# Weight stream moved in two-unit DMAs with a separate split stage, constants re-homed to another pool, gate one-hots built eight tokens at a time

A Trainium2 kernel in Tile, reviewed for correctness before it was run.

## The reference

~~~python
import jax, jax.numpy as jnp
from jax import lax
import numpy as np
D_MODEL = 2048
BATCH = 1
SEQ = 512
DEPTH = 1
MIX_WIDTH = D_MODEL
ATTN_WIDTH = MIX_WIDTH // 2
REC_WIDTH = MIX_WIDTH - ATTN_WIDTH
N_ATTN_HEADS = 8
V_HEAD_DIM = ATTN_WIDTH // N_ATTN_HEADS
QK_NOPE_DIM = 128
QK_ROPE_DIM = 64
QK_HEAD_DIM = QK_NOPE_DIM + QK_ROPE_DIM
Q_LORA_RANK = 512
KV_LORA_RANK = 256
ROPE_THETA = 10000.0
Q_BLOCK = 128
N_REC_HEADS = 8
REC_HEAD_DIM = REC_WIDTH // N_REC_HEADS
CONV_WIDTH = 4
LRU_C = 8.0
N_PEER_HEADS = 8
PEER_TOPK = 16
N_KEYS = 128
N_EXPERTS = N_KEYS * N_KEYS
PEER_QUERY_DIM = 256
PEER_HALF = PEER_QUERY_DIM // 2
TOKEN_CHUNK = 128
EPS = 1e-6
OFF_CQ = 0
OFF_CKV = OFF_CQ + Q_LORA_RANK
OFF_KR = OFF_CKV + KV_LORA_RANK
OFF_XR = OFF_KR + QK_ROPE_DIM
OFF_YG = OFF_XR + REC_WIDTH
IN_COLS = OFF_YG + REC_WIDTH
kernel_name = "hymba_mla_rglru_peer_layer"
def rms_norm(t, g):
    tf = t.astype(jnp.float32)
    y = tf * lax.rsqrt(jnp.mean(tf * tf, axis=-1, keepdims=True) + EPS)
    return (y * g.astype(jnp.float32)).astype(t.dtype)
def rope_tables(positions):
    half = QK_ROPE_DIM // 2
    inv_freq = ROPE_THETA ** (-jnp.arange(half, dtype=jnp.float32) / half)
    ang = positions.astype(jnp.float32)[..., None] * inv_freq
    return jnp.cos(ang), jnp.sin(ang)
def apply_rope(t, cos, sin):
    tf = t.astype(jnp.float32)
    t1, t2 = jnp.split(tf, 2, axis=-1)
    out = jnp.concatenate([t1 * cos - t2 * sin, t1 * sin + t2 * cos], axis=-1)
    return out.astype(t.dtype)
def causal_block_attention(q, k, v):
    S = q.shape[2]
    scale = QK_HEAD_DIM ** -0.5
    diag = jnp.tril(jnp.ones((Q_BLOCK, Q_BLOCK), dtype=bool))
    outs = []
    for blk in range(S // Q_BLOCK):
        start = blk * Q_BLOCK
        end = start + Q_BLOCK
        s = jnp.einsum('bhqd,bhkd->bhqk', q[:, :, start:end], k[:, :, :end],
                       preferred_element_type=jnp.float32) * scale
        mask = jnp.concatenate([jnp.ones((Q_BLOCK, start), dtype=bool), diag], axis=1)
        p = jax.nn.softmax(jnp.where(mask, s, -jnp.inf), axis=-1).astype(v.dtype)
        outs.append(jnp.einsum('bhqk,bhkd->bhqd', p, v[:, :, :end]))
    return jnp.concatenate(outs, axis=2)
def mla_group(c_q, c_kv, k_rope, cos, sin, q_norm_g, w_uq, kv_norm_g, w_ukv, q_head_g, k_head_g):
    B, S, _ = c_q.shape
    q = (rms_norm(c_q, q_norm_g) @ w_uq).reshape(B, S, N_ATTN_HEADS, QK_HEAD_DIM)
    kv = (rms_norm(c_kv, kv_norm_g) @ w_ukv).reshape(B, S, N_ATTN_HEADS, QK_NOPE_DIM + V_HEAD_DIM)
    k_nope, v = kv[..., :QK_NOPE_DIM], kv[..., QK_NOPE_DIM:]
    k_r = jnp.broadcast_to(k_rope[:, :, None, :], (B, S, N_ATTN_HEADS, QK_ROPE_DIM))
    k = jnp.concatenate([k_nope, k_r], axis=-1)
    q = rms_norm(q, q_head_g)
    k = rms_norm(k, k_head_g)
    c, s = cos[:, :, None, :], sin[:, :, None, :]
    q = jnp.concatenate([q[..., :QK_NOPE_DIM], apply_rope(q[..., QK_NOPE_DIM:], c, s)], axis=-1)
    k = jnp.concatenate([k[..., :QK_NOPE_DIM], apply_rope(k[..., QK_NOPE_DIM:], c, s)], axis=-1)
    o = causal_block_attention(q.transpose(0, 2, 1, 3), k.transpose(0, 2, 1, 3), v.transpose(0, 2, 1, 3))
    return o.transpose(0, 2, 1, 3).reshape(B, S, ATTN_WIDTH)
def _lin_combine(e1, e2):
    a1, b1 = e1
    a2, b2 = e2
    return a1 * a2, a2 * b1 + b2
def rglru_group(x_rec, y_gate, conv_w, conv_b, w_rg, b_rg, w_ig, b_ig, lam):
    B, S, W = x_rec.shape
    xp = jnp.pad(x_rec, ((0, 0), (CONV_WIDTH - 1, 0), (0, 0)))
    xc = conv_b + sum(xp[:, j:j + S] * conv_w[j] for j in range(CONV_WIDTH))
    xh = xc.reshape(B, S, N_REC_HEADS, REC_HEAD_DIM)
    r = jax.nn.sigmoid((jnp.einsum('bshi,hij->bshj', xh, w_rg).reshape(B, S, W) + b_rg).astype(jnp.float32))
    i = jax.nn.sigmoid((jnp.einsum('bshi,hij->bshj', xh, w_ig).reshape(B, S, W) + b_ig).astype(jnp.float32))
    log_a = -LRU_C * r * jax.nn.softplus(-lam.astype(jnp.float32))
    a = jnp.exp(log_a)
    mult = jnp.sqrt(-jnp.expm1(2.0 * log_a))
    b = mult * i * xc.astype(jnp.float32)
    _, h = lax.associative_scan(_lin_combine, (a, b), axis=1)
    out = jax.nn.gelu(y_gate.astype(jnp.float32), approximate=False) * h
    return out.astype(x_rec.dtype)
def peer_ffn(xn, w_q, keys1, keys2, u_tab, v_tab):
    B, S, D = xn.shape
    xt = xn.reshape((B * S) // TOKEN_CHUNK, TOKEN_CHUNK, D)
    def chunk(xc):
        q = (xc @ w_q).reshape(TOKEN_CHUNK, N_PEER_HEADS, 2, PEER_HALF).astype(jnp.float32)
        s1 = jnp.einsum('chd,hnd->chn', q[:, :, 0], keys1.astype(jnp.float32))
        s2 = jnp.einsum('chd,hnd->chn', q[:, :, 1], keys2.astype(jnp.float32))
        v1, i1 = lax.top_k(s1, PEER_TOPK)
        v2, i2 = lax.top_k(s2, PEER_TOPK)
        cand = (v1[..., :, None] + v2[..., None, :]).reshape(TOKEN_CHUNK, N_PEER_HEADS, PEER_TOPK * PEER_TOPK)
        top, pos = lax.top_k(cand, PEER_TOPK)
        e = (jnp.take_along_axis(i1, pos // PEER_TOPK, axis=-1) * N_KEYS
             + jnp.take_along_axis(i2, pos % PEER_TOPK, axis=-1))
        g = jax.nn.softmax(top, axis=-1)
        ug = jnp.take(u_tab, e, axis=0)
        act = jax.nn.gelu(jnp.einsum('chkd,cd->chk', ug, xc).astype(jnp.float32), approximate=False)
        vg = jnp.take(v_tab, e, axis=0)
        return jnp.einsum('chk,chkd->cd', (g * act).astype(xc.dtype), vg)
    return lax.map(chunk, xt).reshape(B, S, D)
def setup_inputs(seed: int = 0) -> dict:
    key = jax.random.key(seed)
    ks = jax.random.split(key, 32)
    L, D = DEPTH, D_MODEL
    f32 = jnp.float32
    def nrm(k, shape, scale):
        return jax.random.normal(k, shape, f32) * scale
    def gain(k, n):
        return 1.0 + 0.05 * jax.random.normal(k, (L, n), f32)
    x = jax.random.normal(ks[0], (BATCH, SEQ, D), f32)
    start = jax.random.randint(ks[1], (BATCH, 1), 0, 4096, dtype=jnp.int32)
    positions = start + jnp.arange(SEQ, dtype=jnp.int32)[None, :]
    ac = jax.random.uniform(ks[2], (L, REC_WIDTH), f32, 0.9, 0.999)
    a0 = ac ** (1.0 / LRU_C)
    lru_lambda = jnp.log(a0) - jnp.log1p(-a0)
    return {
        "x": x,
        "positions": positions,
        "mix_norm_g": gain(ks[3], D),
        "w_in": nrm(ks[4], (L, D, IN_COLS), D ** -0.5),
        "q_norm_g": gain(ks[5], Q_LORA_RANK),
        "w_uq": nrm(ks[6], (L, Q_LORA_RANK, N_ATTN_HEADS * QK_HEAD_DIM), Q_LORA_RANK ** -0.5),
        "kv_norm_g": gain(ks[7], KV_LORA_RANK),
        "w_ukv": nrm(ks[8], (L, KV_LORA_RANK, N_ATTN_HEADS * (QK_NOPE_DIM + V_HEAD_DIM)), KV_LORA_RANK ** -0.5),
        "q_head_norm_g": gain(ks[9], QK_HEAD_DIM),
        "k_head_norm_g": gain(ks[10], QK_HEAD_DIM),
        "conv_w": nrm(ks[11], (L, CONV_WIDTH, REC_WIDTH), CONV_WIDTH ** -0.5),
        "conv_b": nrm(ks[12], (L, REC_WIDTH), 0.01),
        "w_rgate": nrm(ks[13], (L, N_REC_HEADS, REC_HEAD_DIM, REC_HEAD_DIM), REC_HEAD_DIM ** -0.5),
        "b_rgate": nrm(ks[14], (L, REC_WIDTH), 0.1),
        "w_igate": nrm(ks[15], (L, N_REC_HEADS, REC_HEAD_DIM, REC_HEAD_DIM), REC_HEAD_DIM ** -0.5),
        "b_igate": nrm(ks[16], (L, REC_WIDTH), 0.1),
        "lru_lambda": lru_lambda,
        "attn_out_norm_g": gain(ks[17], ATTN_WIDTH),
        "rec_out_norm_g": gain(ks[18], REC_WIDTH),
        "w_out": nrm(ks[19], (L, MIX_WIDTH, D), MIX_WIDTH ** -0.5),
        "ffn_norm_g": gain(ks[20], D),
        "peer_w_q": nrm(ks[21], (L, D, N_PEER_HEADS * PEER_QUERY_DIM), D ** -0.5),
        "peer_keys_1": nrm(ks[22], (L, N_PEER_HEADS, N_KEYS, PEER_HALF), PEER_HALF ** -0.5),
        "peer_keys_2": nrm(ks[23], (L, N_PEER_HEADS, N_KEYS, PEER_HALF), PEER_HALF ** -0.5),
        "peer_u": nrm(ks[24], (L, N_EXPERTS, D), D ** -0.5),
        "peer_v": nrm(ks[25], (L, N_EXPERTS, D), (N_PEER_HEADS * PEER_TOPK) ** -0.5),
    }
def reference(x, positions, mix_norm_g, w_in, q_norm_g, w_uq, kv_norm_g, w_ukv, q_head_norm_g,
              k_head_norm_g, conv_w, conv_b, w_rgate, b_rgate, w_igate, b_igate, lru_lambda,
              attn_out_norm_g, rec_out_norm_g, w_out, ffn_norm_g, peer_w_q, peer_keys_1,
              peer_keys_2, peer_u, peer_v):
    cos, sin = rope_tables(positions)
    for l in range(DEPTH):
        h = rms_norm(x, mix_norm_g[l])
        proj = h @ w_in[l]
        c_q = proj[..., OFF_CQ:OFF_CKV]
        c_kv = proj[..., OFF_CKV:OFF_KR]
        k_rope = proj[..., OFF_KR:OFF_XR]
        x_rec = proj[..., OFF_XR:OFF_YG]
        y_gate = proj[..., OFF_YG:IN_COLS]
        attn = mla_group(c_q, c_kv, k_rope, cos, sin, q_norm_g[l], w_uq[l], kv_norm_g[l], w_ukv[l],
                         q_head_norm_g[l], k_head_norm_g[l])
        rec = rglru_group(x_rec, y_gate, conv_w[l], conv_b[l], w_rgate[l], b_rgate[l], w_igate[l],
                          b_igate[l], lru_lambda[l])
        mixed = jnp.concatenate([rms_norm(attn, attn_out_norm_g[l]), rms_norm(rec, rec_out_norm_g[l])], axis=-1)
        x = x + mixed @ w_out[l]
        x = x + peer_ffn(rms_norm(x, ffn_norm_g[l]), peer_w_q[l], peer_keys_1[l], peer_keys_2[l],
                         peer_u[l], peer_v[l])
    return x
_drawn_inputs = setup_inputs
def setup_inputs(seed=0):
    import zlib
    import numpy as np
    out = dict(_drawn_inputs(seed))
    spreads = {}
    factors = {'b_rgate': 4.958, 'b_igate': 2.925, 'ffn_norm_g': 7.413}
    for name, (base, spread) in spreads.items():
        noise = np.random.default_rng([zlib.crc32(name.encode()), seed]).standard_normal(out[name].shape)
        drawn = base * np.exp(spread * noise) if base else spread * noise
        out[name] = __import__('jax').numpy.asarray(drawn.astype(out[name].dtype))
    for name, factor in factors.items():
        out[name] = (out[name] * factor).astype(out[name].dtype)
    return out
~~~

## The kernel before

This version passed the check below.

Parts that the change does not touch are left out, as marked.

~~~python
import math
import numpy as np
import concourse.bass as bass
import concourse.tile as tile
from concourse import mybir
F32 = mybir.dt.float32
F32R = mybir.dt.float32r
BF = mybir.dt.bfloat16
I32 = mybir.dt.int32
U32 = mybir.dt.uint32
AF = mybir.ActivationFunctionType
OP = mybir.AluOpType
AX = mybir.AxisListType
PSUM = bass.MemoryType.PSUM
DRAM = bass.MemoryType.DRAM
S, D = 512, 2048
KT = D // 128
EPS = 1e-6
NTT = S // 128
NBLK = 128
GRP = 4
TD = S - 128
PARK = 44
C_MIX, C_QN, C_KVN, C_QHN, C_QHR, C_KHN, C_KHR = 0, 16, 20, 22, 23, 24, 25
C_CW, C_CB, C_BR, C_BI, C_LAM, C_GA, C_GB = 26, 58, 66, 74, 82, 90, 98
C_FG = 106
NVEC = 122
K_ID, K_PERM, K_SEL, K_SELR, K_SELK, K_IOTA, K_INVF, K_SGN, K_I16 = 0, 128, 256, 271, 286, 294, 422, 423, 424
NCST = 440
def body(tc, nc, d, dbg=None):
    v, s, g, pe, sy = nc.vector, nc.scalar, nc.gpsimd, nc.tensor, nc.sync
    stop = d.get("stop")
    stk = []
    def pool(name, bufs=1, **kw):
        cm = tc.tile_pool(name=name, bufs=bufs, **kw)
        p = cm.__enter__()
        stk.append((p, cm))
        return p
    def close(p):
        i = [q is p for q, _ in stk].index(True)
        cm = stk.pop(i)[1]
        cm.__exit__(None, None, None)
    cp = pool("const")
    base = pool("base")
    accp = pool("acc")
    acc = accp.tile([128, NTT, D], F32, name="acc")
    pp = pool("psum", bufs=8, space=PSUM)
    def bank():
        return pp.tile([128, 512], F32, name="ps")
    vec = cp.tile([128, NVEC], F32, name="vec")
    sy.dma_start(vec, d["vec"])
    cst = cp.tile([128, NCST], F32, name="cst")
    ident = cst[:, K_ID:K_ID + 128]
    ones = cp.tile([128, 128], F32, name="ones")
    v.memset(ones, 1.0)
    identb = cp.tile([128, 128], BF, name="identb")
    maskb = cp.tile([128, 128], BF, name="maskb")
    def col(c):
        return vec[:, c:c + 1]
    order = []
    for m in range(6):
        order += [("win", m, 0), ("win", m, 1)]
    order.append(("wkr",))
    for h in range(8):
        order += [("win", 6 + h, 0), ("win", 6 + h, 1), ("win", 14 + h, 0), ("win", 14 + h, 1)]
    for hb in range(2):
        order += [("wv", hb)] + [("wuq", hb, u) for u in range(3)] + [("wuk", hb)]
        order += [("wo", dc, 4 + u) for dc in (2 * hb, 2 * hb + 1) for u in range(4)]
    order += [("wo", dc, u) for dc in range(4) for u in range(4)]
    order += [("wq", m, 0, u) for m in range(16) for u in range(2)]
    order = [(k[0], k[1], k[3]) if k[0] == "wq" else k for k in order]
    JOBS = [("S", b) for b in range(PARK)]
    for gi in range(PARK // GRP, NBLK // GRP + 1):
        for i in range(GRP):
            if gi < NBLK // GRP:
                JOBS.append(("S", gi * GRP + i))
            if gi > PARK // GRP:
                JOBS.append(("V", gi - 1, i))
    for gi in range(PARK // GRP):
        for i in range(4):
            JOBS.append(("V", gi, i))
    for j in JOBS:
        if j[0] == "S":
            order += [("ud", j[1], 0), ("ud", j[1], 1)]
        else:
            order += [("vd", j[1], j[2], 0), ("vd", j[1], j[2], 1)]
    pools = [base]
    live = {id(base): 0}
    limit = [0]
    ready, nxt, used, last = {}, [0], [0], [None]
    def unit_src(key):
        if key[0] in ("win", "wq"):
            return d[key[0]][key[1], :, key[2]]
        a = d[key[0]]
        for i in key[1:]:
            a = a[i]
        return a
    def emit_next():
        ps = pools if nxt[0] < limit[0] else pools[:1]
        ps = [p for p in ps if live[id(p)] < 2]
        if nxt[0] >= len(order) or not ps:
            return False
        key = order[nxt[0]]
        nxt[0] += 1
        p = min(ps, key=lambda p: live[id(p)])
        live[id(p)] += 1
        raw = p.tile([128, 1024], F32, name="raw", bufs=2)
        sy.dma_start(raw, unit_src(key))
        hi = p.tile([128, 1024], F32R, name="hi", bufs=2)
        lo = p.tile([128, 1024], F32R, name="lo", bufs=2)
        s.activation(hi, raw, AF.Copy)
        v.tensor_tensor(lo, raw, hi.bitcast(F32), op=OP.subtract)
        ready[key] = (hi, lo, p)
        return True
    def need(*key):
        assert order[used[0]] == key, (order[used[0]], key)
        if last[0] is not None:
            live[id(last[0])] -= 1
        while emit_next():
            pass
        used[0] += 1
        hi, lo, last[0] = ready.pop(key)
        return hi, lo
    def open_extra(name, until):
        p = pool(name)
        pools.append(p)
        live[id(p)] = 0
        limit[0] = order.index(until) if until else len(order)
        return p
    def close_extra(p):
        pools.remove(p)
        assert all(r[2] is not p for r in ready.values())
        if last[0] is p:
            last[0] = None
        close(p)
    def mm3(out, ah, al, bh, bl, start, stop):
        pe.matmul(out, ah, bh, start=start, stop=False)
        pe.matmul(out, ah, bl, start=False, stop=False)
        pe.matmul(out, al, bh, start=False, stop=stop)
    def rsqrt(out, ssq, n, tmp):
        v.tensor_scalar(tmp, ssq, 1.0 / n, EPS, op0=OP.mult, op1=OP.add)
        s.activation(tmp, tmp, AF.Sqrt)
        v.reciprocal(out, tmp)
    MBp = pool("MB")
    MBH = MBp.tile([128, 8, S], F32R, name="MBH")
    MBL = MBp.tile([128, 8, S], F32R, name="MBL")
    sqB = MBp.tile([128, S], F32, name="sqB")
    xbig = pool("xbig")
    XH = xbig.tile([128, KT, S], F32R, name="XH")
    XL = xbig.tile([128, KT, S], F32R, name="XL")
    ex = open_extra("ex0", ("wv", 0))
    xp = pool("xp")
    sl = acc.rearrange("p t (a c) -> p (t a) c", c=512)
    craw, kr, rb = sl[:, 0:6, :], sl[:, 6, :], sl[:, 7, :]
    for i in range(8):
        raw = xp.tile([128, 1024], F32, name="xs", bufs=2)
        sy.dma_start(raw, d["xT"][:, 2 * i:2 * i + 2, :])
        for j in range(2):
            k = 2 * i + j
            xs = raw[:, j * 512:(j + 1) * 512]
            s.activation(XH[:, k, :], xs, AF.Copy, scale=col(C_MIX + k))
            v.scalar_tensor_tensor(XL[:, k, :], xs, col(C_MIX + k), XH[:, k, :].bitcast(F32),
                                   op0=OP.mult, op1=OP.subtract)
        if i in (0, 1):
            emit_next()
    sy.dma_start(cst, d["cst"])
    v.tensor_copy(identb, ident)
    jp = xp.tile([128, 128], F32, name="jp")
    g.iota(jp, pattern=[[1, 128]], base=0, channel_multiplier=-1, allow_small_or_imprecise_dtypes=True)
    v.tensor_scalar(maskb, jp, 0.0, -1e30, op0=OP.is_gt, op1=OP.mult)
    def proj(m):
        ps = bank()
        for hf in range(2):
            hi, lo = need("win", m, hf)
            for k in range(8):
                kk = hf * 8 + k
                mm3(ps, hi[:, k * 128:(k + 1) * 128], lo[:, k * 128:(k + 1) * 128], XH[:, kk, :], XL[:, kk, :],
                    kk == 0, kk == KT - 1)
        return ps
    ssx = xp.tile([128, 2 * NTT], F32, name="ssx")
    pj = []
    for m in range(5):
        pj.append(proj(m))
        if m < 4:
            for j in range(2):
                raw = xp.tile([128, 1024], F32, name="xs", bufs=2)
                sy.dma_start(raw, d["xn"][m * 128:(m + 1) * 128, j * 1024:(j + 1) * 1024])
                s.activation(raw, raw, AF.Square, accum_out=ssx[:, 2 * m + j:2 * m + j + 1])
    rx = xp.tile([128, NTT], F32, name="rx")
    rt = xp.tile([128, NTT], F32, name="rt")
    v.tensor_reduce(rt, ssx.rearrange("p (t j) -> p t j", j=2), axis=AX.X, op=OP.add)
    rsqrt(rx, rt, D, rt)
    pj.append(proj(5))
    pb = bank()
    for t in range(NTT):
        pe.matmul(pb[:, t * 128:(t + 1) * 128], rx[:, t:t + 1].to_broadcast([128, 128]), ident,
                  start=True, stop=True)
    v.tensor_copy(rb, pb)
    for m in range(6):
        v.tensor_tensor(craw[:, m, :], pj[m], rb, op=OP.mult)
    krp = bank()
    hi, lo = need("wkr")
    for k in range(KT):
        mm3(krp[:64], hi[:, k * 64:(k + 1) * 64], lo[:, k * 64:(k + 1) * 64], XH[:, k, :], XL[:, k, :],
            k == 0, k == KT - 1)
    v.tensor_tensor(kr[:64], krp[:64], rb[:64], op=OP.mult)
    krd = pool("krd", space=DRAM)
    krb = krd.tile([64, S], F32, name="krb")
    sy.dma_start(krb, kr[:64])
    lam = vec[:, C_LAM:C_LAM + 8]
    lt = xp.tile([128, 8, 8], F32, name="lt")
# ... lines 212 to 224 left out
    spn = cp.tile([128, 8], F32, name="spn")
    spp = cp.tile([128, 8], F32, name="spp")
# ... lines 227 to 230 left out
    def rec_in(hp, mid):
        xpad = xp.tile([128, 2, S + 3], F32, name="xpad", bufs=1)
        v.memset(xpad[:, :, 0:3], 0.0)
        yg = sl[:, 6:8, :] if hp == 3 else xp.tile([128, 2, S], F32, name="yg", bufs=1)
        wg = xp.tile([128, 4, 128], F32, name="wg", bufs=2)
        sy.dma_start(wg, d["wg"][:, hp])
        pgs = []
        for i in range(2):
# ... lines 239 to 245 left out
            py = proj(14 + h)
            pr, pi = bank(), bank()
            pe.matmul(pr, wg[:, 2 * i, :], xc[:, i, :], start=True, stop=True)
            pe.matmul(pi, wg[:, 2 * i + 1, :], xc[:, i, :], start=True, stop=True)
            pgs.append((pr, pi))
            v.tensor_tensor(yg[:, i, :], py, rb, op=OP.mult)
            if i == 0:
                mid()
        return pgs, yg
    def rec_out(hp, pgs, yg):
        for i in range(2):
# ... lines 257 to 270 left out
        for i in range(2):
            h = 2 * hp + i
            v.tensor_tensor_scan(xc[:, i, :], ga[:, i, :], gi[:, i, :], 0.0, op0=OP.mult, op1=OP.add)
            v.tensor_tensor(xc[:, i, :], xc[:, i, :], yg[:, i, :], op=OP.mult)
            s.activation(MBH[:, h, :], xc[:, i, :], AF.Copy, scale=col(C_GB + h))
            v.scalar_tensor_tensor(MBL[:, h, :], xc[:, i, :], col(C_GB + h), MBH[:, h, :].bitcast(F32),
                                   op0=OP.mult, op1=OP.subtract)
            if h == 0:
                s.activation(sqB, xc[:, i, :], AF.Square)
            else:
                s.activation(th[:, i, :], xc[:, i, :], AF.Square)
                g.tensor_tensor(sqB, sqB, th[:, i, :], op=OP.add)
    def low_sums():
        for lo_, n in ((0, 4), (4, 2)):
            cs = xp.tile([128, 1024], F32, name="xs", bufs=2)[:, :S]
            s.activation(cs, craw[:, lo_, :], AF.Square)
            for i in range(1, n):
                sq = xp.tile([128, S], F32, name="yg2", bufs=2)
                s.activation(sq, craw[:, lo_ + i, :], AF.Square)
                g.tensor_tensor(cs, cs, sq, op=OP.add)
            css.append(cs)
    def low_norm(lo_, n, cb, j):
        ps = bank()
        pe.matmul(ps, ones, css[j], start=True, stop=True)
        rc2 = xp.tile([128, S], F32, name="yg2", bufs=2)
        rsqrt(css[j], ps, 128 * n, rc2)
        for i in range(n):
            c = craw[:, lo_ + i, :]
            v.scalar_tensor_tensor(c, c, col(cb + i), css[j], op0=OP.mult, op1=OP.mult)
    mids = [low_sums, lambda: low_norm(0, 4, C_QN, 0), lambda: low_norm(4, 2, C_KVN, 1), lambda: None]
# ... lines 301 to 308 left out
    CAH = cap.tile([128, 10, S], F32R, name="CAH")
    CAL = cap.tile([128, 10, S], F32R, name="CAL")
    for i in range(6):
        s.activation(CAH[:, i, :], craw[:, i, :], AF.Copy)
        v.tensor_tensor(CAL[:, i, :], craw[:, i, :], CAH[:, i, :].bitcast(F32), op=OP.subtract)
    ap = pool("attn")
    def cols_rsqrt(sq, name):
        ps = bank()
        for t in range(NTT):
            pe.matmul(ps[:, t:t + 1], sq[:, t * 128:(t + 1) * 128], ones[:, 0:1], start=True, stop=True)
        r = cp.tile([128, NTT], F32, name=name)
        r2 = cp.tile([128, NTT], F32, name=name + "t")
        rsqrt(r, ps[:, :NTT], 1024, r2)
        return r
    OP_PS = {}
    def out_unit(mh, ml, dc, c0, u, rname, sq):
        if u == 0:
            OP_PS[0] = [bank() for _ in range(NTT)]
        pss = OP_PS[0]
        hi, lo = need("wo", dc, c0 // 2 + u)
        for t in range(NTT):
            for c in range(2):
# ... lines 331 to 345 left out
    cosT = ap.tile([128, S], F32, name="cosT")
    sinT = ap.tile([128, S], F32, name="sinT")
    ang = ap.tile([128, S], F32, name="ang")
# ... lines 349 to 352 left out
    MAGIC = 12582912.0
# ... lines 354 to 371 left out
    kr2 = ap.tile([128, S], F32, name="qrx", bufs=3)
    sy.dma_start(kr2[0:64], krb)
    sy.dma_start(kr2[64:128], krb)
    krsq = ap.tile([128, S], F32, name="krsq")
    s.activation(krsq[:64], kr2[:64], AF.Square)
    krot = ap.tile([128, S], F32, name="krot")
# ... lines 378 to 380 left out
    sqA = cap.tile([128, S], F32, name="sqA")
    scale = 192 ** -0.5
    offs = [0, 128, 384, 768]
    for hb in range(2):
        vn = ap.tile([128, NTT, 512], F32, name="vn")
# ... lines 386 to 402 left out
        def tile_sq(src, sl_):
            sq = ap.tile([128, S], F32, name="sq", bufs=2)
# ... lines 405 to 412 left out
        for u in range(3):
            hi, lo = need("wuq", hb, u)
            for m in range(2):
# ... lines 416 to 421 left out
                if i < 4:
                    t_ = ap.tile([128, S], F32, name=f"qn{i}")
# ... lines 424 to 426 left out
                else:
                    t_ = ap.tile([128, S], F32, name="qrx", bufs=3)
# ... lines 429 to 431 left out
                    t2 = ap.tile([128, S], F32, name=f"qr{i - 4}")
# ... lines 433 to 437 left out
        for m in range(4):
# ... lines 439 to 443 left out
            t_ = ap.tile([128, S], F32, name=f"kn{m}")
# ... lines 445 to 449 left out
        rr = ap.tile([128, S], F32, name="rr", bufs=1)
        rr2 = ap.tile([128, S], F32, name="sq", bufs=2)
        rsqrt(rr[:8], ssq[:8], 192, rr2[:8])
        bunit(8 * hb)
        rq = ap.tile([128, NTT, 8], F32, name="rq", bufs=2)
# ... lines 455 to 462 left out
        for j in range(2):
# ... lines 464 to 467 left out
            t_ = ap.tile([128, S], F32, name=f"kr{j}")
            v.tensor_tensor(t_, krot, ps, op=OP.mult)
            krh.append(t_)
        for i in range(4):
# ... lines 472 to 476 left out
            P = ap.tile([128, 1280], F32, name="P", bufs=2)
            for b in range(NTT):
# ... lines 479 to 484 left out
                sm = ap.tile([128, 4], F32, name="sm", bufs=8)
# ... lines 486 to 499 left out
            for kb in range(NTT):
# ... lines 501 to 506 left out
                PT = ap.tile([128, S], F32, name="PT", bufs=3)
# ... lines 508 to 516 left out
            else:
                sq = ap.tile([128, S], F32, name="sq", bufs=2)
# ... lines 519 to 524 left out
    s2 = cp.tile([128, 4 * NTT], F32, name="s2")
# ... lines 526 to 540 left out
    xg = xgp.tile([128, D], F32, name="xg")
    W0 = xgp.tile([128, 128], F32, name="W0")
    E0 = xgp.tile([128, 128], I32, name="E0")
    G0 = xgp.tile([128, 128], F32, name="G0")
    dots = xgp.tile([128, 128], F32, name="dots")
    fbig = pool("fbig")
    XH = fbig.tile([128, NTT, KT, 128], F32R, name="FH")
    XL = fbig.tile([128, NTT, KT, 128], F32R, name="FL")
    ex = open_extra("ex2", None)
    fp = pool("ffn")
    r2 = cp.tile([128, NTT], F32, name="r2")
    r2t = cp.tile([128, NTT], F32, name="r2t")
# ... lines 553 to 555 left out
    grow = fp.tile([128, D], F32, name="grow")
    sy.dma_start(grow, d["fg"].to_broadcast([128, D]))
    for t in range(NTT):
        xn = fp.tile([128, D], F32, name=f"xn{t}")
        if t % 2:
            v.tensor_scalar(xn, acc[:, t, :], r2[:, t:t + 1], None, op0=OP.mult)
        else:
            s.activation(xn, acc[:, t, :], AF.Copy, scale=r2[:, t:t + 1])
        xns.append(xn)
    for k in range(KT):
        ps = bank()
        for t in range(NTT):
            pe.transpose(ps[:, t * 128:(t + 1) * 128], xns[t][:, k * 128:(k + 1) * 128], ident)
        pv = ps.rearrange("p (t c) -> p t c", t=NTT)
        s.activation(XH[:, :, k, :], pv, AF.Copy, scale=col(C_FG + k))
        v.scalar_tensor_tensor(XL[:, :, k, :], pv, col(C_FG + k), XH[:, :, k, :].bitcast(F32),
                               op0=OP.mult, op1=OP.subtract)
    v.tensor_tensor(xg, xns[0], grow, op=OP.mult)
    close(fp)
    egp = pool("eg", side="right")
    e1T = egp.tile([128, TD, 2], BF, name="e1T")
    e2T = egp.tile([128, TD, 2], BF, name="e2T")
    g3T = egp.tile([128, 3, TD, 2], BF, name="g3T")
    NCH = TD // 32
    dr = pool("dr", space=DRAM)
    GD = dr.tile([NCH, NBLK // GRP, 128, GRP * 32], F32, name="GD")
    AD = dr.tile([PARK, 128, TD], F32, name="AD")
    pkp = pool("park")
    def s_matmuls(b, ps):
        for hf in range(2):
            hi, lo = need("ud", b, hf)
            for k in range(8):
                kk = hf * 8 + k
                mm3(ps, hi[:, k * 128:(k + 1) * 128], lo[:, k * 128:(k + 1) * 128],
                    XH[:, 1:, kk, :], XL[:, 1:, kk, :], kk == 0, kk == KT - 1)
    parked = [0]
    def park():
        b = parked[0]
        if b >= PARK:
            return
        parked[0] += 1
        ps = bank()
        s_matmuls(b, ps[:, :TD])
        a = pkp.tile([128, TD], F32, name="pact", bufs=2)
        s.activation(a, ps[:, :TD], AF.Gelu)
        s.dma_start(AD[b], a)
    tk = pool("topk")
    keys = tk.tile([128, 16, 128], F32, name="keys")
    sy.dma_start(keys, d["keys"])
    VI = {}
    for t in range(NTT):
        VI[t] = (tk.tile([128, 16, 16], U32, name=f"ix{t}"),
                 tk.tile([128, 8, 16], F32, name=f"tv{t}"),
                 tk.tile([128, 8, 16], U32, name=f"tp{t}"))
    vals = {}
    def scores(m, qT):
        sc = bank()
        for t in range(NTT):
            ts = slice(t * 128, (t + 1) * 128)
            pe.matmul(sc[:, ts], qT[:, ts], keys[:, m, :], start=True, stop=True)
        vv = tk.tile([128, NTT, 16], F32, name="vv", bufs=4)
        for t in range(NTT):
            ts = slice(t * 128, (t + 1) * 128)
            ix = VI[t][0]
            mr = tk.tile([128, 128], F32, name="mr", bufs=2)
# ... lines 621 to 626 left out
        if m % 2 == 0:
            return
        h = m // 2
        for t in range(NTT):
            cand = tk.tile([128, 256], F32, name="cand", bufs=2)
            v.tensor_tensor(cand.rearrange("p (a b) -> p a b", b=16),
                            vals[m - 1][:, t, :, None].to_broadcast([128, 16, 16]),
                            vals[m][:, t, None, :].to_broadcast([128, 16, 16]), op=OP.add)
            tv, tp = VI[t][1:]
            v.max(tv[:, h, 0:8], cand)
# ... lines 637 to 641 left out
    for m in range(16):
        ps = bank()
        for uh in range(2):
            hi, lo = need("wq", m, uh)
            for k in range(8):
                kk = uh * 8 + k
                mm3(ps, hi[:, k * 128:(k + 1) * 128], lo[:, k * 128:(k + 1) * 128],
                    XH[:, :, kk, :], XL[:, :, kk, :], kk == 0, kk == KT - 1)
            if uh == 0 and prev:
                scores(*prev)
        qT = tk.tile([128, S], F32, name="qT", bufs=2)
        s.activation(qT, ps, AF.Copy)
        prev = m, qT
    park()
    scores(*prev)
    i16x = tk.tile([128, 16, 128], BF, name="i16x")
    v.tensor_copy(i16x, cst[:, K_I16:K_I16 + 16, None].to_broadcast([128, 16, 128]))
    parts = {}
    def turn(t):
        ef, gf = parts[t]
        ps = bank()
        c = slice((t - 1) * 128, t * 128)
        for i, src in enumerate((ef[0], ef[1], gf)):
            pe.transpose(ps[:, i * 128:(i + 1) * 128], src, ident)
        s.activation(e1T[:, c], ps[:, 0:128, None].to_broadcast([128, 128, 2]), AF.Copy)
        s.activation(e2T[:, c], ps[:, 128:256, None].to_broadcast([128, 128, 2]), AF.Copy)
        rem = tk.tile([128, 128], F32, name="rem")
        s.activation(rem, ps[:, 256:384], AF.Copy)
        for i in range(3):
            v.tensor_copy(g3T[:, i, c], rem[:, :, None].to_broadcast([128, 128, 2]))
            if i < 2:
                v.tensor_tensor(rem, rem, g3T[:, i, c, 0], op=OP.subtract)
    for t in range(NTT):
        park()
        ix, tv, tp = VI[t]
        ixf = tk.tile([128, 8, 2, 16], BF, name="ixf")
        s.activation(ixf.rearrange("p h s k -> p (h s) k"), ix, AF.Copy)
        ef = []
        for sd in range(2):
            au = tk.tile([128, 128], U32, name="au")
            if sd == 0:
                v.tensor_scalar(au, tp.rearrange("p h k -> p (h k)"), 4, None, op0=OP.logical_shift_right)
            else:
                v.tensor_scalar(au, tp.rearrange("p h k -> p (h k)"), 15, None, op0=OP.bitwise_and)
            af = tk.tile([128, 128], BF, name="af")
            s.activation(af, au, AF.Copy)
            eq = tk.tile([128, 16, 128], BF, name="eq")
            v.tensor_tensor(eq, i16x, af[:, None, :].to_broadcast([128, 16, 128]), op=OP.is_equal)
            kx = ixf[:, :, sd, :].rearrange("p h j -> p j h")[:, :, :, None].to_broadcast([128, 16, 8, 16])
            e4 = eq.rearrange("p j (h k) -> p j h k", k=16)
            v.tensor_tensor(e4, e4, kx, op=OP.mult)
            for n in (8, 4, 2):
                v.tensor_tensor(eq[:, :n], eq[:, :n], eq[:, n:2 * n], op=OP.add)
            e = tk.tile([128, 128], F32, name=f"ef{sd}", bufs=2)
            v.tensor_tensor(e, eq[:, 0], eq[:, 1], op=OP.add)
            ef.append(e)
        gg = tk.tile([128, 8, 16], F32, name="gg", bufs=2)
        v.tensor_tensor(gg, tv, tv[:, :, 0:1].to_broadcast([128, 8, 16]), op=OP.subtract)
        s.activation(gg, gg, AF.Exp)
        gs = tk.tile([128, 8], F32, name="gs")
        v.tensor_reduce(gs, gg, axis=AX.X, op=OP.add)
        v.reciprocal(gs, gs)
        v.tensor_tensor(gg, gg, gs[:, :, None].to_broadcast([128, 8, 16]), op=OP.mult)
        gf = gg.rearrange("p h k -> p (h k)")
        if t == 0:
# ... lines 707 to 714 left out
    close(tk)
    rowp = pool("rowp")
    rows, ng = {}, [0, 0]
    def gather(*pools):
        j = ng[0]
        if j >= 256:
            return
        ng[0] += 1
        r = pools[j % len(pools)].tile([128, D], F32, name="row", bufs=1)
        g.indirect_dma_start(out=r, out_offset=None, in_=d["un" if j < 128 else "vn"],
                             in_offset=bass.IndirectOffsetOnAxis(ap=E0[:, j % 128:j % 128 + 1], axis=0))
        rows[j] = r
    def side(*pools):
        j = ng[1]
        if j >= 256:
            return
        ng[1] += 1
        r = rows.pop(j)
        if j < 128:
            v.scalar_tensor_tensor(r, r, 1.0, xg, op0=OP.mult, op1=OP.mult, accum_out=dots[:, j:j + 1])
            if j == 127:
                s.activation(W0, dots, AF.Gelu)
                v.tensor_tensor(W0, W0, G0, op=OP.mult)
        else:
            v.scalar_tensor_tensor(acc[:, 0, :], r, W0[:, j - 128:j - 127], acc[:, 0, :], op0=OP.mult, op1=OP.add)
            if j == 255:
                g.dma_start(d["out"][0:128, :], acc[:, 0, :])
        gather(*pools)
    gp = pool("gate")
    iox = gp.tile([128, 64, 2], BF, name="iox")
    v.tensor_copy(iox, cst[:, K_IOTA:K_IOTA + 128].rearrange("p (a b) -> p a b", b=2))
    gather(rowp)
    NT = 4
    NB4 = TD // NT
    oh = {}
    def onehots(q):
        o2 = gp.tile([128, NT, 64, 2], BF, name="o2", bufs=3)
        o1 = gp.tile([128, NT, 64, 2], BF, name="o1", bufs=1)
        o3 = gp.tile([128, 3, NT, 64, 2], BF, name="o3", bufs=3)
        c = slice(NT * q, NT * q + NT)
        sh = [128, NT, 64, 2]
        io = iox[:, None].to_broadcast(sh)
        v.tensor_tensor(o2, io, e2T[:, c, None].to_broadcast(sh), op=OP.is_equal)
        v.tensor_tensor(o1, io, e1T[:, c, None].to_broadcast(sh), op=OP.is_equal)
        for j in range(3):
            v.tensor_tensor(o3[:, j], o1, g3T[:, j, c, None].to_broadcast(sh), op=OP.mult)
        oh[q] = (o2.rearrange("p t a b -> p t (a b)"), o3.rearrange("p j t a b -> p j t (a b)"))
    stg = [None]
    def gate_mm(q):
        o2, o1 = oh.pop(q)
        if q % 8 == 0:
            stg[0] = gp.tile([128, 128, 32], F32, name="stg", bufs=1)
        ps = bank()
        for i in range(4):
            for j in range(3):
                pe.matmul(ps[:, i * 128:(i + 1) * 128], o2[:, i], o1[:, j, i], start=j == 0, stop=j == 2)
        qq = q % 8
        s.activation(stg[0][:, :, qq * 4:(qq + 1) * 4].rearrange("p a t -> p t a"),
                     ps.rearrange("p (t a) -> p t a", t=4), AF.Copy)
        if qq == 7:
            s.dma_start(GD[q // 8].rearrange("g p x -> p g x"), stg[0].rearrange("p (g a) t -> p g (a t)", a=GRP))
    for q in range(2):
        onehots(q)
    for q in range(NB4):
        if q % 3 == 0:
            park()
            if q % 6 == 3 or q > 42:
                side(rowp)
        if q + 2 < NB4:
            onehots(q + 2)
        gate_mm(q)
    while parked[0] < PARK:
        park()
    close(gp)
    close(egp)
    close(pp)
    ps_s = pool("ps_s", space=PSUM)
    ps_v = pool("ps_v", space=PSUM)
    ep = pool("ep")
    ctx = tc.manual_schedule()
    ctx.__enter__()
    Pt, Gt, At = {}, {}, {}
    def gates(gi):
        G = ep.tile([128, NCH, GRP, 32], F32, name="G", bufs=2)
        sy.dma_start(G.rearrange("p c a t -> p c (a t)"), GD[:, gi].rearrange("c p x -> p c x"))
        Gt[gi] = G
    pcnt = [0]
    def gated(a, b, mid=None):
        gi, bi = divmod(b, GRP)
        av = a.rearrange("p (c t) -> p c t", t=32)
        v.tensor_tensor(av, av, Gt[gi][:, :, bi, :], op=OP.mult)
# ... lines 806 to 809 left out
        else:
            ph = ep.tile([128, 3, 128], F32R, name=f"ph{q}")
            pl = ep.tile([128, 3, 128], F32R, name=f"pl{q}")
        a3 = a.rearrange("p (c t) -> p c t", t=128)
        s.activation(ph, a3, AF.Copy)
        if mid:
            mid()
# ... lines 817 to 819 left out
    def pace(x):
        debt[0] += x
        while debt[0] >= 1:
            debt[0] -= 1
            side(rowp, ep)
    gather(rowp, ep)
    post = []
    def fetch(b):
        if b < PARK:
            At[b] = ep.tile([128, TD], F32, name="act2", bufs=4)
            sy.dma_start(At[b], AD[b])
    vs = [j[1] for j in JOBS if j[0] == "V" and j[2] == 0]
    vnext = dict(zip(vs, vs[1:]))
    RATE = 0.585
    for ji in range(PARK, len(JOBS)):
        job = JOBS[ji]
        if job[0] == "S":
            b = job[1]
            if b % GRP == 1 and b + GRP < NBLK:
                gates(b // GRP + 1)
            ps = ps_s.tile([128, TD], F32, name="pS", bufs=2)
            for hf in range(2):
                hi, lo = need("ud", b, hf)
                for k in range(8):
                    kk = hf * 8 + k
                    mm3(ps, hi[:, k * 128:(k + 1) * 128], lo[:, k * 128:(k + 1) * 128],
                        XH[:, 1:, kk, :], XL[:, 1:, kk, :], kk == 0, kk == KT - 1)
                if ji == PARK and hf == 0:
                    gates(b // GRP)
                for f in post:
                    f()
                post = []
                pace(RATE)
            def fin(ps=ps, b=b):
                a = pkp.tile([128, TD], F32, name="pact", bufs=2)
                s.activation(a, ps, AF.Gelu)
                gated(a, b)
            post.append(fin)
        else:
            _, gi, dc = job
            gn = vnext.get(gi)
            tail = gn is not None and gn < PARK // GRP
            if tail and dc == 0 and gi == NBLK // GRP - 1:
                gates(gn)
                for b in range(2):
                    fetch(gn * GRP + b)
            if tail:
                fetch(gn * GRP + dc + 2)
            if gn is not None and dc == 1 and vnext.get(gn) is not None and vnext[gn] < PARK // GRP:
                gates(vnext[gn])
            pss = [ps_v.tile([128, 512], F32, name="pV", bufs=6) for _ in range(3)]
            for pr in range(2):
                hi, lo = need("vd", gi, dc, pr)
                for t in range(3):
                    for bj in range(2):
                        ph, pl = Pt[gi * GRP + 2 * pr + bj]
                        cs = slice(bj * 512, (bj + 1) * 512)
                        pe.matmul(pss[t], ph[:, t, :], hi[:, cs], start=pr + bj == 0, stop=False)
                        pe.matmul(pss[t], ph[:, t, :], lo[:, cs], start=False, stop=False)
                        pe.matmul(pss[t], pl[:, t, :], hi[:, cs], start=False, stop=pr + bj == 2)
                for f in post:
                    f()
                post = []
                if tail and pr == 1:
                    b = gn * GRP + dc
                    gated(At.pop(b), b)
                pace(0.43 if tail else RATE)
            def fin(pss=pss, dc=dc, gi=gi):
                for t in range(3):
                    a = acc[:, 1 + t, dc * 512:(dc + 1) * 512]
                    v.tensor_tensor(a, pss[t], a, op=OP.add)
                if gi == vs[-1]:
                    o = d["out"][128:, dc * 512:(dc + 1) * 512].rearrange("(t p) c -> p t c", p=128)
                    s.dma_start(o, acc[:, 1:, dc * 512:(dc + 1) * 512])
            post.append(fin)
    for f in post:
        f()
    while ng[1] < 256:
        side(rowp, ep)
    ctx.__exit__(None, None, None)
    while stk:
        close(stk[-1][0])
def layout(a):
    c = np.ascontiguousarray
    x = a["x"][0]
    o = {"xn": c(x), "xT": c(x.T.reshape(KT, 128, S).transpose(1, 0, 2)), "pos": c(a["positions"])}
    w = a["w_in"][0]
    wm = np.concatenate([w[:, :768], w[:, 832:]], axis=1)
    o["win"] = c(wm.reshape(2, 8, 128, 22, 128).transpose(3, 2, 0, 1, 4)).reshape(22, 128, 2, 1024)
    o["wkr"] = c(w[:, 768:832].reshape(KT, 128, 64).transpose(1, 0, 2)).reshape(128, 1024)
    wuq = a["w_uq"][0].reshape(4, 128, 8, 192)
    tl = []
    for hb in range(2):
        hs = range(4 * hb, 4 * hb + 4)
        m = [wuq[:, :, h, :128] for h in hs]
        m += [np.concatenate([wuq[:, :, 4 * hb + 2 * j, 128:], wuq[:, :, 4 * hb + 2 * j + 1, 128:]], axis=-1)
              for j in range(2)]
        tl.append(np.stack(m))
    o["wuq"] = c(np.stack(tl).reshape(2, 3, 2, 4, 128, 128).transpose(0, 1, 4, 2, 3, 5)).reshape(2, 3, 128, 1024)
    wkv = a["w_ukv"][0].reshape(2, 128, 8, 256)
    o["wuk"] = c(wkv[..., :128].reshape(2, 128, 2, 4, 128).transpose(2, 1, 3, 0, 4)).reshape(2, 128, 1024)
    o["wv"] = c(wkv[..., 128:].reshape(2, 128, 2, 512).transpose(2, 1, 0, 3)).reshape(2, 128, 1024)
    wg = np.stack([a["w_rgate"][0], a["w_igate"][0]], axis=1)
    o["wg"] = c(wg.reshape(4, 4, 128, 128).transpose(2, 0, 1, 3))
    o["wo"] = c(a["w_out"][0].reshape(8, 2, 128, 4, 512).transpose(3, 0, 2, 1, 4)).reshape(4, 8, 128, 1024)
    o["wq"] = c(a["peer_w_q"][0].reshape(2, 8, 128, 16, 128).transpose(3, 2, 0, 1, 4)).reshape(16, 128, 2, 1024)
    ky = np.stack([a["peer_keys_1"][0], a["peer_keys_2"][0]], axis=1)
    o["keys"] = c(ky.reshape(16, 128, 128).transpose(2, 0, 1))
    o["un"] = c(a["peer_u"][0])
    o["vn"] = c(a["peer_v"][0])
    o["ud"] = c(o["un"].reshape(128, 128, 2, 8, 128).transpose(0, 2, 4, 3, 1)).reshape(128, 2, 128, 1024)
    o["vd"] = c(o["vn"].reshape(32, 2, 2, 128, 4, 512).transpose(0, 4, 1, 3, 2, 5)).reshape(32, 4, 2, 128, 1024)
    o["fg"] = c(a["ffn_norm_g"])
    vec = np.zeros((128, NVEC), x.dtype)
    vec[:, C_MIX:C_MIX + 16] = a["mix_norm_g"][0].reshape(16, 128).T
    vec[:, C_QN:C_QN + 4] = a["q_norm_g"][0].reshape(4, 128).T
    vec[:, C_KVN:C_KVN + 2] = a["kv_norm_g"][0].reshape(2, 128).T
    for cn, cr, n in ((C_QHN, C_QHR, "q_head_norm_g"), (C_KHN, C_KHR, "k_head_norm_g")):
        vec[:, cn] = a[n][0][:128]
        vec[:64, cr] = a[n][0][128:]
        vec[64:, cr] = a[n][0][128:]
    vec[:, C_CW:C_CW + 32] = a["conv_w"][0].reshape(4, 8, 128).transpose(2, 0, 1).reshape(128, 32)
    for cn, n in ((C_CB, "conv_b"), (C_BR, "b_rgate"), (C_BI, "b_igate"), (C_LAM, "lru_lambda"),
                  (C_GA, "attn_out_norm_g"), (C_GB, "rec_out_norm_g")):
        vec[:, cn:cn + 8] = a[n][0].reshape(8, 128).T
    vec[:, C_FG:C_FG + 16] = a["ffn_norm_g"][0].reshape(16, 128).T
    o["vec"] = vec
    k = np.zeros((128, NCST), np.float32)
# ... lines 948 to 958 left out
    o["cst"] = k
    return o
def kernel(**inputs):
    import concourse.bacc as bacc
    from concourse.bass_utils import run_bass_kernel_spmd
    arrays = layout({n: np.asarray(a) for n, a in inputs.items()})
    nc = bacc.Bacc("TRN2", target_bir_lowering=False, num_devices=1)
    d = {n: nc.dram_tensor("in_" + n, a.shape, mybir.dt.from_np(a.dtype), kind="ExternalInput").ap()
         for n, a in arrays.items()}
    d["out"] = nc.dram_tensor("out", (S, D), F32, kind="ExternalOutput").ap()
    with tile.TileContext(nc) as tc:
        body(tc, nc, d)
    r = run_bass_kernel_spmd(nc, [{"in_" + n: a for n, a in arrays.items()}], core_ids=[0])
    return r.results[0]["out"].reshape(1, S, D)
~~~

## The change

The weight stream now loads two 1024-column units in one 8 KiB-per-partition DMA. A `bring` stage issues loads ahead, and a `split` stage makes the hi/lo pairs as slots come free. The host layouts of `wo`, `ud` and `vd` change so that both halves of a pair lie in one contiguous row. The gate phase builds one-hots for eight tokens at a time with two buffers, using a slice of `o3` as scratch. Three small constants move out of the whole-kernel pool to make room for this.

~~~diff
--- before.py
+++ after.py
@@ -50,26 +50,29 @@
     vec = cp.tile([128, NVEC], F32, name="vec")
     sy.dma_start(vec, d["vec"])
     cst = cp.tile([128, NCST], F32, name="cst")
     ident = cst[:, K_ID:K_ID + 128]
-    ones = cp.tile([128, 128], F32, name="ones")
-    v.memset(ones, 1.0)
-    identb = cp.tile([128, 128], BF, name="identb")
-    maskb = cp.tile([128, 128], BF, name="maskb")
     def col(c):
         return vec[:, c:c + 1]
-    order = []
+    groups = []
     for m in range(6):
-        order += [("win", m, 0), ("win", m, 1)]
-    order.append(("wkr",))
+        if m == 0:
+            groups += [([("win", 0, u)], d["win"][0][:, u]) for u in range(2)]
+        else:
+            groups.append(([("win", m, 0), ("win", m, 1)], d["win"][m]))
+    groups.append(([("wkr",)], d["wkr"]))
     for h in range(8):
-        order += [("win", 6 + h, 0), ("win", 6 + h, 1), ("win", 14 + h, 0), ("win", 14 + h, 1)]
+        groups += [([("win", m, 0), ("win", m, 1)], d["win"][m]) for m in (6 + h, 14 + h)]
+    def wo_pairs(dc, lo_):
+        return [([("wo", dc, u), ("wo", dc, u + 1)], d["wo"][dc, u // 2]) for u in (lo_, lo_ + 2)]
     for hb in range(2):
-        order += [("wv", hb)] + [("wuq", hb, u) for u in range(3)] + [("wuk", hb)]
-        order += [("wo", dc, 4 + u) for dc in (2 * hb, 2 * hb + 1) for u in range(4)]
-    order += [("wo", dc, u) for dc in range(4) for u in range(4)]
-    order += [("wq", m, 0, u) for m in range(16) for u in range(2)]
-    order = [(k[0], k[1], k[3]) if k[0] == "wq" else k for k in order]
+        groups.append(([("wv", hb)], d["wv"][hb]))
+        groups += [([("wuq", hb, u)], d["wuq"][hb, u]) for u in range(3)]
+        groups.append(([("wuk", hb)], d["wuk"][hb]))
+        groups += wo_pairs(2 * hb, 4) + wo_pairs(2 * hb + 1, 4)
+    for dc in range(4):
+        groups += wo_pairs(dc, 0)
+    groups += [([("wq", m, 0), ("wq", m, 1)], d["wq"][m]) for m in range(16)]
     JOBS = [("S", b) for b in range(PARK)]
     for gi in range(PARK // GRP, NBLK // GRP + 1):
         for i in range(GRP):
             if gi < NBLK // GRP:
@@ -80,39 +83,56 @@
         for i in range(4):
             JOBS.append(("V", gi, i))
     for j in JOBS:
         if j[0] == "S":
-            order += [("ud", j[1], 0), ("ud", j[1], 1)]
+            groups.append(([("ud", j[1], 0), ("ud", j[1], 1)], d["ud"][j[1]]))
         else:
-            order += [("vd", j[1], j[2], 0), ("vd", j[1], j[2], 1)]
+            groups.append(([("vd", j[1], j[2], 0), ("vd", j[1], j[2], 1)], d["vd"][j[1], j[2]]))
+    order = [k for keys, _ in groups for k in keys]
     pools = [base]
-    live = {id(base): 0}
+    live, busy = {id(base): 0}, {id(base): False}
     limit = [0]
+    moved, raws = [0, 0], []
     ready, nxt, used, last = {}, [0], [0], [None]
-    def unit_src(key):
-        if key[0] in ("win", "wq"):
-            return d[key[0]][key[1], :, key[2]]
-        a = d[key[0]]
-        for i in key[1:]:
-            a = a[i]
-        return a
-    def emit_next():
+    def bring():
+        if moved[0] >= len(groups):
+            return False
+        keys, src = groups[moved[0]]
+        ps = pools if moved[1] + len(keys) <= limit[0] else pools[:1]
+        ps = [p for p in ps if not busy[id(p)]]
+        if not ps:
+            return False
+        p = ps[0]
+        moved[0] += 1
+        moved[1] += len(keys)
+        busy[id(p)] = True
+        raw = p.tile([128, 2048], F32, name="raw", bufs=1)[:, :len(keys) * 1024]
+        sy.dma_start(raw, src if len(keys) == 1 else src.rearrange("p u c -> p (u c)"))
+        raws.append([raw, p, len(keys), 0])
+        return True
+    def split():
         ps = pools if nxt[0] < limit[0] else pools[:1]
         ps = [p for p in ps if live[id(p)] < 2]
-        if nxt[0] >= len(order) or not ps:
+        if not raws or not ps:
             return False
-        key = order[nxt[0]]
-        nxt[0] += 1
+        r = raws[0]
+        raw = r[0][:, r[3] * 1024:(r[3] + 1) * 1024]
+        r[3] += 1
         p = min(ps, key=lambda p: live[id(p)])
         live[id(p)] += 1
-        raw = p.tile([128, 1024], F32, name="raw", bufs=2)
-        sy.dma_start(raw, unit_src(key))
         hi = p.tile([128, 1024], F32R, name="hi", bufs=2)
         lo = p.tile([128, 1024], F32R, name="lo", bufs=2)
         s.activation(hi, raw, AF.Copy)
         v.tensor_tensor(lo, raw, hi.bitcast(F32), op=OP.subtract)
-        ready[key] = (hi, lo, p)
+        ready[order[nxt[0]]] = (hi, lo, p)
+        nxt[0] += 1
+        if r[3] == r[2]:
+            raws.pop(0)
+            busy[id(r[1])] = False
         return True
+    def emit_next():
+        a = bring()
+        return split() or a
     def need(*key):
         assert order[used[0]] == key, (order[used[0]], key)
         if last[0] is not None:
             live[id(last[0])] -= 1
@@ -123,14 +143,14 @@
         return hi, lo
     def open_extra(name, until):
         p = pool(name)
         pools.append(p)
-        live[id(p)] = 0
+        live[id(p)], busy[id(p)] = 0, False
         limit[0] = order.index(until) if until else len(order)
         return p
     def close_extra(p):
         pools.remove(p)
-        assert all(r[2] is not p for r in ready.values())
+        assert all(r[2] is not p for r in ready.values()) and all(r[1] is not p for r in raws)
         if last[0] is p:
             last[0] = None
         close(p)
     def mm3(out, ah, al, bh, bl, start, stop):
@@ -144,8 +164,12 @@
     MBp = pool("MB")
     MBH = MBp.tile([128, 8, S], F32R, name="MBH")
     MBL = MBp.tile([128, 8, S], F32R, name="MBL")
     sqB = MBp.tile([128, S], F32, name="sqB")
+    ones = MBp.tile([128, 128], F32, name="ones")
+    v.memset(ones, 1.0)
+    identb = MBp.tile([128, 128], BF, name="identb")
+    maskb = MBp.tile([128, 128], BF, name="maskb")
     xbig = pool("xbig")
     XH = xbig.tile([128, KT, S], F32R, name="XH")
     XL = xbig.tile([128, KT, S], F32R, name="XL")
     ex = open_extra("ex0", ("wv", 0))
@@ -743,46 +767,46 @@
     gp = pool("gate")
     iox = gp.tile([128, 64, 2], BF, name="iox")
     v.tensor_copy(iox, cst[:, K_IOTA:K_IOTA + 128].rearrange("p (a b) -> p a b", b=2))
     gather(rowp)
-    NT = 4
-    NB4 = TD // NT
+    NT = 8
+    NB8 = TD // NT
     oh = {}
     def onehots(q):
-        o2 = gp.tile([128, NT, 64, 2], BF, name="o2", bufs=3)
-        o1 = gp.tile([128, NT, 64, 2], BF, name="o1", bufs=1)
-        o3 = gp.tile([128, 3, NT, 64, 2], BF, name="o3", bufs=3)
+        o2 = gp.tile([128, NT, 64, 2], BF, name="o2", bufs=2)
+        o3 = gp.tile([128, 3, NT, 64, 2], BF, name="o3", bufs=2)
         c = slice(NT * q, NT * q + NT)
         sh = [128, NT, 64, 2]
         io = iox[:, None].to_broadcast(sh)
         v.tensor_tensor(o2, io, e2T[:, c, None].to_broadcast(sh), op=OP.is_equal)
-        v.tensor_tensor(o1, io, e1T[:, c, None].to_broadcast(sh), op=OP.is_equal)
+        v.tensor_tensor(o3[:, 2], io, e1T[:, c, None].to_broadcast(sh), op=OP.is_equal)
         for j in range(3):
-            v.tensor_tensor(o3[:, j], o1, g3T[:, j, c, None].to_broadcast(sh), op=OP.mult)
+            v.tensor_tensor(o3[:, j], o3[:, 2], g3T[:, j, c, None].to_broadcast(sh), op=OP.mult)
         oh[q] = (o2.rearrange("p t a b -> p t (a b)"), o3.rearrange("p j t a b -> p j t (a b)"))
     stg = [None]
     def gate_mm(q):
         o2, o1 = oh.pop(q)
-        if q % 8 == 0:
+        if q % 4 == 0:
             stg[0] = gp.tile([128, 128, 32], F32, name="stg", bufs=1)
-        ps = bank()
-        for i in range(4):
-            for j in range(3):
-                pe.matmul(ps[:, i * 128:(i + 1) * 128], o2[:, i], o1[:, j, i], start=j == 0, stop=j == 2)
-        qq = q % 8
-        s.activation(stg[0][:, :, qq * 4:(qq + 1) * 4].rearrange("p a t -> p t a"),
-                     ps.rearrange("p (t a) -> p t a", t=4), AF.Copy)
-        if qq == 7:
-            s.dma_start(GD[q // 8].rearrange("g p x -> p g x"), stg[0].rearrange("p (g a) t -> p g (a t)", a=GRP))
-    for q in range(2):
-        onehots(q)
-    for q in range(NB4):
-        if q % 3 == 0:
+        for hf in range(2):
+            ps = bank()
+            for i in range(4):
+                for j in range(3):
+                    pe.matmul(ps[:, i * 128:(i + 1) * 128], o2[:, 4 * hf + i], o1[:, j, 4 * hf + i],
+                              start=j == 0, stop=j == 2)
+            c = (q % 4) * 8 + hf * 4
+            s.activation(stg[0][:, :, c:c + 4].rearrange("p a t -> p t a"),
+                         ps.rearrange("p (t a) -> p t a", t=4), AF.Copy)
+        if q % 4 == 3:
+            s.dma_start(GD[q // 4].rearrange("g p x -> p g x"), stg[0].rearrange("p (g a) t -> p g (a t)", a=GRP))
+    onehots(0)
+    for q in range(NB8):
+        if q % 4 != 3:
             park()
-            if q % 6 == 3 or q > 42:
-                side(rowp)
-        if q + 2 < NB4:
-            onehots(q + 2)
+        if q % 2 == 1:
+            side(rowp)
+        if q + 1 < NB8:
+            onehots(q + 1)
         gate_mm(q)
     while parked[0] < PARK:
         park()
     close(gp)
@@ -920,16 +944,16 @@
     o["wuk"] = c(wkv[..., :128].reshape(2, 128, 2, 4, 128).transpose(2, 1, 3, 0, 4)).reshape(2, 128, 1024)
     o["wv"] = c(wkv[..., 128:].reshape(2, 128, 2, 512).transpose(2, 1, 0, 3)).reshape(2, 128, 1024)
     wg = np.stack([a["w_rgate"][0], a["w_igate"][0]], axis=1)
     o["wg"] = c(wg.reshape(4, 4, 128, 128).transpose(2, 0, 1, 3))
-    o["wo"] = c(a["w_out"][0].reshape(8, 2, 128, 4, 512).transpose(3, 0, 2, 1, 4)).reshape(4, 8, 128, 1024)
+    o["wo"] = c(a["w_out"][0].reshape(8, 2, 128, 4, 512).transpose(3, 0, 2, 1, 4).reshape(4, 4, 2, 128, 1024).transpose(0, 1, 3, 2, 4))
     o["wq"] = c(a["peer_w_q"][0].reshape(2, 8, 128, 16, 128).transpose(3, 2, 0, 1, 4)).reshape(16, 128, 2, 1024)
     ky = np.stack([a["peer_keys_1"][0], a["peer_keys_2"][0]], axis=1)
     o["keys"] = c(ky.reshape(16, 128, 128).transpose(2, 0, 1))
     o["un"] = c(a["peer_u"][0])
     o["vn"] = c(a["peer_v"][0])
-    o["ud"] = c(o["un"].reshape(128, 128, 2, 8, 128).transpose(0, 2, 4, 3, 1)).reshape(128, 2, 128, 1024)
-    o["vd"] = c(o["vn"].reshape(32, 2, 2, 128, 4, 512).transpose(0, 4, 1, 3, 2, 5)).reshape(32, 4, 2, 128, 1024)
+    o["ud"] = c(o["un"].reshape(128, 128, 2, 8, 128).transpose(0, 4, 2, 3, 1)).reshape(128, 128, 2, 1024)
+    o["vd"] = c(o["vn"].reshape(32, 2, 2, 128, 4, 512).transpose(0, 4, 3, 1, 2, 5)).reshape(32, 4, 128, 2, 1024)
     o["fg"] = c(a["ffn_norm_g"])
     vec = np.zeros((128, NVEC), x.dtype)
     vec[:, C_MIX:C_MIX + 16] = a["mix_norm_g"][0].reshape(16, 128).T
     vec[:, C_QN:C_QN + 4] = a["q_norm_g"][0].reshape(4, 128).T
~~~

## The check

The check is the build for the chip, then a run in the instruction-level simulator with its race detector on. The run must end, and the outputs must be finite and agree with the reference within bounds. The ways it can end:

A. it passes
B. a data race: two accesses to the same memory (SBUF, PSUM or DRAM) that nothing orders, a PSUM bank conflict among them
C. a semaphore race: a wait that different increments can meet, or an increment or clear that is not ordered with a wait and can change what the wait sees
D. deadlock or hang: instructions wait on each other for ever, whether the build finds the cycle, the simulator stops, or the run times out
E. NaN or inf turns up in an output or on the way
F. wrong values: finite, but they differ from the reference by more than the check allows
G. a read of memory that was never written or still holds another tile's data, or an access out of bounds
H. the build refuses the kernel: no space, an operand or instruction that the hardware rules do not allow, or a check of the builder such as low-precision accumulation
I. the chip stops the program with an error

## The review, before the run

**SBUF space in the gate phase is the tightest point.**
- The weight pools keep their size. `raw` was 2×4 KiB and is now 1×8 KiB, so each pool stays at 24576 bytes.
- The one-hots grow. Before: o2 3×1024, o1 1024, o3 3×3072, in all 13312. Now: o2 2×2048, o3 2×6144, in all 16384.
- Live while `gp` is open, in bytes per partition:
  - visible const tiles about 2592, base 24576, acc 32768, ex2 24576
  - xgp 10240, fbig 65536, pkp 3072, egp 7680, rowp 8192
  - gp 33024, which includes `stg` 16384 and `iox` 256
- The sum is 212256. The Trainium skill's SBUF page gives about 208 KiB usable, which is 212992. About 700 bytes remain.
- With `ones`, `identb` and `maskb` still in `cp` the sum would be 213280 and would not fit, so the move is what makes room.
- A hidden `cp` tile of more than about 700 bytes would break the build. The visible ones are small.
- Earlier phases with `MBp` open lose 1 KiB in `cp` and gain 1 KiB in `MBp`, so they are unchanged.

**Lifetime of the moved constants.**
- They are created after `pp` and before any visible use: `low_norm`, the `identb` copy, `maskb`, `cols_rsqrt`.
- The last likely reader of `ones` is `cols_rsqrt` for the attention group in the final `wo` units.
- `MBp` must still be open there, and its close is in left-out lines. Nothing in that phase needs its 35 KiB early: const, base, acc, MB and the CA pool come to about 136 KiB.
- The visible FFN, top-k and gate code uses `ident`, not these tiles.

**Stream bookkeeping.**
- `raws` is FIFO, and its head always matches `order[nxt[0]]`.
- In `need`, if the key is not ready then `nxt == used`. Every live count is then zero, so `split` can run; if `raws` is empty, no pool is busy and `bring` can run. `ready.pop(key)` therefore finds its key.
- `busy` clears only after both halves are split. The next DMA into the single `raw` slot is emitted after all readers of the old one, and Tile orders that reuse.
- hi/lo keep two slots per pool. The oldest is freed by matmuls already emitted before the next `need`.
- All waits point to earlier code, also under `manual_schedule`, so no cycle appears.
- `close_extra(ex)`: only groups wholly below `limit` enter the extra pool, through `moved[1] + len(keys) <= limit[0]`. By then they are all consumed, so the assertion holds.
- One-unit groups write and read only the first 1024 columns of `raw`.

**Layouts.**
- `ud` becomes (b, p, hf, k, e) and `vd` becomes (g, dc, p, pr, bj, c). Cutting at column 1024 gives the old halves.
- `wo` is (4, 4, 128, 2, 1024), with `c(...)` outermost. `u // 2` gives 2 and 3 for units 4–7, and 0 and 1 for units 0–3.
- The flattened key order equals the old one, including the B units before the A units.

**Gate phase.**
- `o3[:, 2]` holds the equality mask. Products for j=0 and j=1 read it before j=2 overwrites it in place, element on element.
- `onehots(q+1)` reuses the slots of q−1, whose `gate_mm` is already emitted.
- TD/8 = 48 trips. Column offset `(q % 4) * 8 + hf * 4` covers 0..31, and 12 DMAs fill `GD`.
- Each PSUM bank runs four sequential groups on disjoint columns. A later start clears only written-bits, and earlier groups are already finished. Two banks per trip come from eight.
- `side` ran 16+8 = 24 times before and runs 24 times now. `ng[0]` is 25 at the handover, so the rowp/ep parity is kept.
- Parks: 5 visible before the loop, 36 calls inside it, and any still left are drained by `while parked[0] < PARK`.

**Numerics.** The same products and accumulation order are kept. No dtype changes.

Least trust goes to the SBUF margin, together with the unseen close of `MBp`.

Chances: A 76%, B 3%, C 1%, D 4%, E 1%, F 3%, G 4%, H 7%, I 1%.

Forecast: A

## The result

The version passed the check. It also gave the right result on a Trainium2 chip.

## Why

The build, the simulator run and a chip run all came out right. No earlier try and no run with a part left out is shown, so the "slips" below are reasoned from the code and not run.

**One `raw` slot per pool.** `bring` takes a pool only if `not busy[id(p)]`. `split` clears the flag only when `r[3] == r[2]`, after the copy and the subtract of every unit in that load have been written down. The next DMA into the slot therefore follows all readers of the old load in code order, and Tile makes it wait for them. Clearing `busy` after the first half would place the new `raw` tile ahead of reads of the old one. That is a slot wait on later code.

**Order of keys.** `raws` is a queue, and `split` labels each result with `order[nxt[0]]`. `order` is flattened from the same `groups` that `bring` walks, so label and data advance together.

**Closing the extra pool.** A group enters it only if `moved[1] + len(keys) <= limit[0]`. With `moved[1] < limit[0]` a pair that straddled the limit could have entered it. At the limits shown the groups end on the limit, but the test does not depend on that.

**Layouts.** `ud` becomes (block, partition, half, k, expert) through `transpose(0, 4, 2, 3, 1)`. `vd` becomes (group, dc, partition, pr, bj, column). `wo` gets `(4, 4, 2, 128, 1024).transpose(0, 1, 3, 2, 4)`, so `d["wo"][dc, u // 2]` is [128, 2, 1024]. Cutting at column 1024 gives back the old units. Swapping `pr` and `bj` in `vd` would have kept every shape and paired weights with the wrong expert blocks.

**Scratch inside `o3`.** The mask lives in `o3[:, 2]`, and the loop overwrites that slice only at j=2, its last pass. A mask kept in `o3[:, 0]` would have been scaled at j=0, and the next two products would have used the scaled copy.

**PSUM groups.** Each bank takes four column groups, one after another, with `start=j == 0`. The Trainium skill's PSUM page says a starting matmul clears the written-bits of the whole bank on its quadrants. This is harmless because each earlier group has finished its three matmuls. With j as the outer loop, the first three column groups would have lost their j=0 product.

**Gate indices.** 384/8 gives 48 trips. The column `(q % 4) * 8 + hf * 4` plus i is the token's place in its chunk of 32, and `q // 4` runs over the 12 chunks of `GD`.

**Gather parity.** `side` runs on odd q, 24 times, as before (16 + 8). One gather precedes the loop, so `ng[0]` is 25 at `gather(rowp, ep)` and row 25 goes to `ep`, while unread row 24 stays in `rowp`. With 23 calls, row 24 would have been gathered into `rowp`'s single `row` slot, whose reader of row 23 comes later in the code. That is a slot wait on later code, inside `manual_schedule`, with a risk of deadlock when the kernel is built.

**Space.** The gate phase counts to about 212,256 bytes per partition, against the roughly 208 KiB that the skill's SBUF page gives as usable. The build accepted it.

**Not settled.** The exact free space is unknown, since the constant pool may hold tiles in lines left out. Whether the old home of `ones`, `identb` and `maskb` would have been refused was not run. The close of `MBp` is in lines left out. The pass shows only that no read of those three tiles was refused and that the values were right.

## On a chip

A simulator pass leaves open the real timing of DMAs and engines; the skill's PSUM page, for example, says overlapping accesses by two engines to one bank and quadrant raise an error on the chip. Here a Trainium2 run also gave the right result, which closes this for that run; nothing shown speaks of repeated runs or of speed.

## The review in hindsight

The forecast was right. Two steps carried it: the byte count of the gate phase, which ended about 700 bytes under the limit, and the bookkeeping step "`busy` clears only after both halves are split". The check that `ng[0]` is 25 at the handover was also worth its line, because an off-by-one in the number of `side` calls would have sent two unread rows to one slot, at the risk of a deadlock; this was not run. The review kept the parity but did not say what losing it would cost.

One weakness is in the support. The figure "about 2592" for the constant pool is not broken down. It is reached from the visible tiles rounded up to 32 bytes, with two assumed calls of `cols_rsqrt`. The statement that the old placement "would not fit" rests on that figure and was not run. The review named this margin and the unseen close of `MBp` as its least trusted places, which was fair.

## What to carry to other kernels

When a load is made coarser than the unit that consumes it, check that the buffer is marked free only after the last sub-unit is read, and that labels and data come from one list. When scratch is folded into a slice of the output, check that the slice is overwritten last. When a loop's trip count changes, recount everything that alternates by a running counter, and sum the bytes of all pools open in the tightest phase.
